# A change to a kernel

A Trainium2 kernel in Tile. Each change is traced through the code before it is run; then its result is given, and at the end why.

## The inputs

From the reference program:

~~~python
D_MODEL = 1024
BATCH = 1
SEQ = 512
DEPTH = 2
N_MIXERS = 2
N_HGRN_LAYERS = (DEPTH + 1) // 2
N_ATTN_LAYERS = DEPTH // 2
HGRN_EXPAND = 128
HGRN_HEADS = D_MODEL // HGRN_EXPAND
HGRN_HEAD_K = HGRN_EXPAND
HGRN_HEAD_V = D_MODEL // HGRN_HEADS
HGRN_CHUNK = 32
ATTN_HEAD_DIM = 64
ATTN_HEADS = D_MODEL // (2 * ATTN_HEAD_DIM)
ATTN_BLOCK = 128
ROPE_THETA = 10000.0
MOE_GROUPS = 4
MOE_EXPERTS_PER_GROUP = 8
MOE_EXPERTS = MOE_GROUPS * MOE_EXPERTS_PER_GROUP
MOE_TOP_K = 2
MOE_FF = D_MODEL // 2
MOE_BLOCK = 256
DEEPNORM_ALPHA = (2 * DEPTH) ** 0.25
DEEPNORM_BETA = (8 * DEPTH) ** -0.25
NORM_EPS = 1e-5
kernel_name = "hybrid_hgrn2_diffattn_hmoe_deepnorm"
_drawn_inputs = setup_inputs
def setup_inputs(seed: int = 0) -> dict:
    key = jax.random.key(seed)
    ks = jax.random.split(key, 24)
    D, F, E = D_MODEL, MOE_FF, MOE_EXPERTS
    nrm = lambda k, shape, s: jax.random.normal(k, shape, jnp.float32) * s
    hgrn_w_in = nrm(ks[6], (N_HGRN_LAYERS, D, 4 * D), D ** -0.5)
    hgrn_w_in = hgrn_w_in.at[:, :, 2 * D:3 * D].multiply(DEEPNORM_BETA)
    attn_w_in = nrm(ks[10], (N_ATTN_LAYERS, D, 3 * D), D ** -0.5)
    attn_w_in = attn_w_in.at[:, :, 2 * D:].multiply(DEEPNORM_BETA)
    return {
        "x": nrm(ks[0], (BATCH, SEQ, D), 1.0),
        "c": nrm(ks[1], (BATCH, D), 1.0),
        "ada_w": nrm(ks[2], (DEPTH, D, 6 * D), 0.5 * D ** -0.5),
        "ada_b": nrm(ks[3], (DEPTH, 6 * D), 0.02),
        "ln_g": 1.0 + nrm(ks[4], (DEPTH, 2, D), 0.02),
        "ln_b": nrm(ks[5], (DEPTH, 2, D), 0.02),
        "hgrn_w_in": hgrn_w_in,
        "hgrn_w_out": nrm(ks[7], (N_HGRN_LAYERS, D, D), DEEPNORM_BETA * D ** -0.5),
        "hgrn_lb": nrm(ks[8], (N_HGRN_LAYERS, HGRN_HEADS * HGRN_HEAD_K), 0.5),
        "hgrn_norm_w": 1.0 + nrm(ks[9], (N_HGRN_LAYERS, HGRN_HEAD_V), 0.02),
        "attn_w_in": attn_w_in,
        "attn_w_out": nrm(ks[11], (N_ATTN_LAYERS, D, D), DEEPNORM_BETA * D ** -0.5),
        "attn_lambda": nrm(ks[12], (N_ATTN_LAYERS, 4, ATTN_HEAD_DIM), 0.1),
        "attn_subln_w": 1.0 + nrm(ks[13], (N_ATTN_LAYERS, 2 * ATTN_HEAD_DIM), 0.02),
        "router_g_w": nrm(ks[14], (DEPTH, D, MOE_GROUPS), D ** -0.5),
        "router_g_b": nrm(ks[15], (DEPTH, MOE_GROUPS), 0.01),
        "router_e_w": nrm(ks[16], (DEPTH, D, E), D ** -0.5),
        "router_e_b": nrm(ks[17], (DEPTH, E), 0.01),
        "moe_w1": nrm(ks[18], (DEPTH, E, D, F), D ** -0.5),
        "moe_w3": nrm(ks[19], (DEPTH, E, D, F), D ** -0.5),
        "moe_w2": nrm(ks[20], (DEPTH, E, F, D), DEEPNORM_BETA * F ** -0.5),
    }
def setup_inputs(seed=0):
    import zlib
    import numpy as np
    out = dict(_drawn_inputs(seed))
    spreads = {}
    factors = {'ada_b': 4.767,
     'hgrn_norm_w': 146.846,
     'attn_lambda': 8.0,
     'attn_subln_w': 110.116,
     'router_g_b': 198.155,
     'router_e_b': 168.593}
    for name, (base, spread) in spreads.items():
        noise = np.random.default_rng([zlib.crc32(name.encode()), seed]).standard_normal(out[name].shape)
        drawn = base * np.exp(spread * noise) if base else spread * noise
        out[name] = __import__('jax').numpy.asarray(drawn.astype(out[name].dtype))
    for name, factor in factors.items():
        out[name] = (out[name] * factor).astype(out[name].dtype)
    return out
~~~

## The kernel

This version passes the check below. Parts that the changes do not touch are left out, as marked.

~~~python
import functools
import math
from contextlib import ExitStack
import concourse.bass as bass
import concourse.tile as tile
from concourse import mybir
from concourse._compat import with_exitstack
F32 = mybir.dt.float32
F32R = mybir.dt.float32r
BF16 = mybir.dt.bfloat16
I32 = mybir.dt.int32
U8 = mybir.dt.uint8
AF = mybir.ActivationFunctionType
OP = mybir.AluOpType
AX = mybir.AxisListType
PSUM = bass.MemoryType.PSUM
DRAM = bass.MemoryType.DRAM
D = 1024
S = 512
P = 128
NT = S // P
ND = D // P
FF = 512
NF = FF // P
NE = 32
NG = 4
NI = 39
NIP = 40
BIG = 3.0e38
MAGIC = 12582912.0
ALPHA = 4.0 ** 0.25
EPS = 1e-5
BLOB = (2 * ND * FF + NF * D)
NH = 8
LAMBDA_INIT = 0.8 - 0.6 * math.exp(-0.3)
class Ctx:
    pass
def make_consts(K):
    nc, pool = K.nc, K.consts
    K.ones_f = pool.tile([P, P], F32, name="ones_f")
    nc.vector.memset(K.ones_f, 1.0)
    K.jp = pool.tile([P, P], I32, name="jp")
    nc.gpsimd.iota(K.jp, pattern=[[1, P]], base=0, channel_multiplier=-1)
    K.ident = pool.tile([P, P], F32, name="ident")
    nc.vector.tensor_scalar(K.ident, K.jp, 0.0, None, op0=OP.is_equal)
    K.before = pool.tile([P, P], BF16, name="before")
    nc.vector.tensor_scalar(K.before, K.jp, 0.0, None, op0=OP.is_gt)
    K.ones_b = pool.tile([P, P], BF16, name="ones_b")
    nc.vector.memset(K.ones_b, 1.0)
    K.iota_f = pool.tile([P, P], F32, name="iota_f")
    nc.gpsimd.iota(K.iota_f, pattern=[[1, P]], base=0, channel_multiplier=0,
                   allow_small_or_imprecise_dtypes=True)
    K.iota_p = pool.tile([P, 1], F32, name="iota_p")
    nc.gpsimd.iota(K.iota_p, pattern=[[0, 1]], base=0, channel_multiplier=1,
                   allow_small_or_imprecise_dtypes=True)
    K.desc = pool.tile([P, NE], F32, name="desc")
    nc.gpsimd.iota(K.desc, pattern=[[-1, NE]], base=NE, channel_multiplier=0,
                   allow_small_or_imprecise_dtypes=True)
    K.tokm = pool.tile([P, 2, NT], F32, name="tokm")
    nc.gpsimd.iota(K.tokm, pattern=[[0, 2], [P, NT]], base=-1024, channel_multiplier=1,
                   allow_small_or_imprecise_dtypes=True)
    K.asgm = pool.tile([P, 2, NT], F32, name="asgm")
    nc.gpsimd.iota(K.asgm, pattern=[[1, 2], [2 * P, NT]], base=-4096, channel_multiplier=2,
                   allow_small_or_imprecise_dtypes=True)
def rsqrt(K, pool, out, v, n, table=False):
    nc = K.nc
    t = pool.tile([P, n], F32, name="rs_t", bufs=2)
# ... lines 68 to 74 left out
    for _ in range(1 if table else 3):
# ... lines 76 to 82 left out
def load_table(K, func):
    K.nc.scalar.activation(K.dummy[:, 1:2], K.dummy[:, 0:1], func)
def weave(main, *others):
    due = [0.0] * len(others)
    for _ in main:
        for i, (g, rate) in enumerate(others):
            due[i] += rate
            while due[i] >= 1.0:
                due[i] -= 1.0
                if next(g, "end") == "end":
                    due[i] = -1e9
def drain(*gens):
    for g in gens:
        for _ in g:
            pass
def alternate(*gens):
    live = list(gens)
    while live:
        for g in list(live):
            if next(g, "end") == "end":
                live.remove(g)
            else:
                yield
def chain(*gens):
    for g in gens:
        yield from g
class Stream:
    def __init__(self, K, blocks, hi=None, lo=None):
        self.K, self.todo, self.ready = K, [(b, j) for b in blocks for j in range(4)], []
        self.hi, self.lo = hi, lo
    def ahead(self, n):
        while len(self.ready) < n and self.todo:
            K, nc = self.K, self.K.nc
            blk, j = self.todo.pop(0)
            raw = K.stage.tile([P, 1024], F32, name="raw", bufs=12)
            nc.sync.dma_start(raw, blk[:, j * 1024:(j + 1) * 1024])
            if self.hi is None:
                hi = K.wp.tile([P, 2, 512], F32R, name="w_hi", bufs=4)
                lo = K.wp.tile([P, 2, 512], F32R, name="w_lo", bufs=4)
            else:
                hi, lo = self.hi[:, 2 * j:2 * j + 2, :], self.lo[:, 2 * j:2 * j + 2, :]
            raw2 = raw.rearrange("p (k n) -> p k n", k=2)
            nc.scalar.activation(hi, raw2, AF.Copy)
            K.lo_eng.tensor_tensor(lo, raw2, hi.bitcast(F32), OP.subtract)
            self.ready.append((hi, lo))
    def take(self):
        self.ahead(3)
        return self.ready.pop(0)
def wout(K, l):
    hi, lo = (K.wp.tile([P, ND, 512], F32R, name=n) for n in ("hh", "hl"))
    K.wout = [Stream(K, [K.w_out[l][0]], hi, lo), Stream(K, [K.w_out[l][1]])]
    for w in K.wout:
        for n in range(1, 5):
            K.lo_eng = K.nc.vector if n % 2 else K.nc.gpsimd
            w.ahead(n)
            yield
    K.lo_eng = K.nc.vector
def proj(K, st, psum, hh, hl, rows, done):
    nc = K.nc
    ps = [psum.tile([P, 512], F32, name=f"pj{i}") for i in range(4)]
    for j in range(4):
        hi, lo = st.take()
        for kk in range(2):
            k = 2 * j + kk
            for i in range(4):
                c = slice(i * P, (i + 1) * P)
                for n, (h, w) in enumerate(((hh, hi), (hl, hi), (hh, lo))):
                    b, e = (k == 0 and n == 0), (k == ND - 1 and n == 2)
                    if rows:
                        nc.tensor.matmul(ps[i], h[:, k, c], w[:, kk, :], start=b, stop=e)
                    else:
                        nc.tensor.matmul(ps[i], w[:, kk, c], h[:, k, :], start=b, stop=e)
                if i == 1 and K.later and k % 2:
                    K.later.pop(0)()
                if i % 2:
                    yield
    for i in range(4):
        done(i, ps[i])
    yield
def proj_rows(K, st, psum, hh, hl, done):
    nc = K.nc
    st.ahead(4)
    W = [st.ready.pop(0) for _ in range(4)]
    yield
    for t in range(NT):
        ps = psum.tile([P, 512], F32, name=f"pj{t}")
        c = slice(t * P, (t + 1) * P)
        for k in range(ND):
            hi, lo = W[k // 2]
            for n, (h, w) in enumerate(((hh, hi), (hl, hi), (hh, lo))):
                nc.tensor.matmul(ps, h[:, k, c], w[:, k % 2, :], start=(k == 0 and n == 0),
                                 stop=(k == ND - 1 and n == 2))
        yield
        done(t, ps)
def ada_half(K, l, s, pool):
    nc = K.nc
    acc = K.ap.tile([P, 512], F32, name="ada_acc", bufs=2)
    for j in range(4):
        w = K.stage.tile([P, 1024], F32, name="raw", bufs=12)
        nc.sync.dma_start(w, K.ada_w[l, s, :, j * 1024:(j + 1) * 1024])
        for i in range(2):
            k = 2 * j + i
            wk, c = w[:, i * 512:(i + 1) * 512], K.cond[:, k:k + 1]
            if pool:
                nc.scalar.activation(wk if k else acc, wk, AF.Copy, scale=c)
                if k:
                    nc.gpsimd.tensor_tensor(acc, acc, wk, OP.add)
            elif k:
                nc.vector.scalar_tensor_tensor(acc, wk, c, acc, op0=OP.mult, op1=OP.add)
            else:
                nc.vector.tensor_scalar(acc, wk, c, None, op0=OP.mult)
        if j < 3:
            yield
    return acc
def ada_cols_end(K, psum, tag, acc, l, v, h, out, plus):
    nc = K.nc
    s = 2 * v + h
    ps = psum.tile([P, 512], F32, name=tag)
    for c in range(4):
        nc.tensor.matmul(ps[:, c:c + 1], acc[:, c * P:(c + 1) * P], K.ones_f[:, 0:1], start=True, stop=True)
    nc.vector.scalar_tensor_tensor(out[:, 4 * h:4 * h + 4], ps[:, 0:4], plus,
                                   K.ada_bT[l][:, 4 * s:4 * s + 4], op0=OP.add, op1=OP.add)
def ada_cols_pe(K, psum, tag, l, v, h, out, plus):
    nc = K.nc
    s = 2 * v + h
    ps = psum.tile([P, 512], F32, name=tag)
    for j in range(4):
        w = K.stage.tile([P, 1024], F32, name="raw", bufs=12)
        nc.sync.dma_start(w, K.ada_w[l, s, :, j * 1024:(j + 1) * 1024])
        for i in range(2):
            k = 2 * j + i
            nc.tensor.matmul(ps[0:1, :], K.cond[:, k:k + 1], w[:, i * 512:(i + 1) * 512],
                             start=(k == 0), stop=(k == ND - 1))
        yield
    r = K.ap.tile([1, 512], F32, name="ada_b", bufs=2)
    nc.scalar.activation(r, ps[0:1, :], AF.Copy)
    ps = psum.tile([P, 512], F32, name=tag)
    for c in range(4):
        nc.tensor.matmul(ps[:, c:c + 1], r[:, c * P:(c + 1) * P], K.ones_f[0:1, 0:1], start=True, stop=True)
    nc.vector.scalar_tensor_tensor(out[:, 4 * h:4 * h + 4], ps[:, 0:4], plus,
                                   K.ada_bT[l][:, 4 * s:4 * s + 4], op0=OP.add, op1=OP.add)
    yield
def ada_row_end(K, psum, tag, acc, l, v, h, plus):
    nc = K.nc
    s = 2 * v + h
    b = K.ap.tile([1, 512], F32, name="ada_b", bufs=2)
    nc.sync.dma_start(b, K.ada_b[l:l + 1, s * 512:(s + 1) * 512])
    ps = psum.tile([P, 512], F32, name=tag)
    nc.tensor.matmul(ps[0:1, :], K.ones_f[:, 0:1], acc, start=True, stop=True)
    nc.vector.scalar_tensor_tensor(b, ps[0:1, :], plus, b, op0=OP.add, op1=OP.add)
    nc.gpsimd.dma_start(K.mod[l][v:v + 1, h * 512:(h + 1) * 512], b)
def ada(K, psum, tag, parts):
    last = None
    for i, (l, v, h, plus, out) in enumerate(parts):
        acc = yield from ada_half(K, l, 2 * v + h, i % 2)
        yield
        if last:
            last()
            yield
        if out is None:
            last = functools.partial(ada_row_end, K, psum, tag, acc, l, v, h, plus)
        else:
            last = functools.partial(ada_cols_end, K, psum, tag, acc, l, v, h, out, plus)
    last()
    yield
def hgrn(K, pool, psum, st, hh, hl, o):
    nc = K.nc
    lbv = pool.tile([P, 8 * 4], F32, name="lbv")
    nc.sync.dma_start(lbv[:, 0:8], K.hgrn_lb)
    e, r, lb, oml = (lbv[:, 8 * i:8 * i + 8] for i in range(4))
    z = pool.tile([P, 8], F32, name="lbz")
    nw = pool.tile([P, P], F32, name="nw")
    nc.sync.dma_start(nw, K.hgrn_norm.to_broadcast([P, P]))
    masks = pool.tile([P, 8, P], U8, name="masks")
    Ad = [pool.tile([P, 4, P], F32, name=f"Ad{i}") for i in range(2)]
    for a in Ad:
        nc.gpsimd.memset(a, 0.0)
    ss = pool.tile([P, NH, NT], F32, name="ss")
    rs = pool.tile([P, NH, NT], F32, name="rs")
    v = [pool.tile([P, NT, 512], F32, name=f"v{i}") for i in range(2)]
    qfk = {}
    def consts():
        nc.vector.tensor_tensor(z, e, e, OP.subtract)
        nc.scalar.activation(z, z, AF.Exp)
        nc.vector.reciprocal(r, z)
        nc.vector.tensor_tensor(z, z, r, OP.mult)
        nc.vector.tensor_tensor(lb, z, z, OP.subtract)
        nc.vector.tensor_scalar(oml, lb, -1.0, 1.0, op0=OP.mult, op1=OP.add)
        tmp = pool.tile([P, 512], F32, name="ada_acc", bufs=2).bitcast(I32)
        it, ip, xs, gt = (tmp[:, i * P:(i + 1) * P] for i in range(4))
        nc.gpsimd.iota(it, pattern=[[1, P]], base=0, channel_multiplier=0)
        nc.gpsimd.iota(ip, pattern=[[0, P]], base=0, channel_multiplier=1)
        nc.vector.tensor_tensor(xs, it, ip, OP.bitwise_xor)
        nc.vector.tensor_tensor(gt, it, ip, OP.is_gt)
        nc.vector.tensor_tensor(xs, xs, gt, OP.mult)
        for i in range(7):
            m = 1 << i
            nc.vector.tensor_scalar(gt, xs, float(2 * m), None, op0=OP.is_lt)
            nc.vector.scalar_tensor_tensor(masks[:, i, :], xs, float(m), gt, op0=OP.is_ge, op1=OP.mult)
        nc.vector.tensor_tensor(masks[:, 7, :], it, ip, OP.is_equal)
    def q_done(half):
        def f(i, ps):
            t = pool.tile([P, S], F32, name="q", bufs=6)
            nc.scalar.activation(t, ps, AF.Copy)
            qfk[4 * half + i] = [t]
        return f
    def z_done(half):
        def g(i, ps):
            h = 4 * half + i
            f = pool.tile([P, S], F32, name="f", bufs=4)
            k = pool.tile([P, S], F32, name="k", bufs=4)
            nc.scalar.activation(f, ps, AF.Sigmoid)
            nc.scalar.activation(k, ps, AF.Sigmoid, scale=-1.0)
            nc.vector.scalar_tensor_tensor(f, k, lb[:, h:h + 1], f, op0=OP.mult, op1=OP.add)
            nc.gpsimd.tensor_scalar(k, k, oml[:, h:h + 1], None, op0=OP.mult)
            qfk[h] += [f, k]
        return g
    def v_done(half):
        def g(t, ps):
            nc.scalar.activation(v[half][:, t, :], ps, AF.Copy)
        return g
    def scan(h):
        q, f, k = qfk[h]
        A = Ad[h % 2]
        def scores():
            return psum.tile([P, 4, P], F32, name="sc", bufs=2)
        sc = scores()
        for b in range(4):
            c = slice(b * P, (b + 1) * P)
            nc.tensor.matmul(sc[:, b, :], k[:, c], q[:, c], start=True, stop=True)
        nc.vector.tensor_tensor(q, q, f, OP.mult)
        nc.vector.copy_predicated(A, masks[:, 7, None, :].to_broadcast([P, 4, P]), sc)
        yield
        F = f
        Ao = pool.tile([P, 6, P], F32, name="Ao", bufs=2)
        for i in range(9):
# ... lines 319 to 321 left out
            if i < 7:
                n = P // (2 * m)
                qv = q.rearrange("p (b n w m) -> p b n w m", b=4, n=n, w=2)
                for b in range(4):
                    nc.tensor.matmul(sc[:, b, 0:64], k[:, b * P:(b + 1) * P], qv[:, b, :, 1, :],
                                     start=True, stop=True)
            elif i == 7:
                for b in range(2):
                    nc.tensor.matmul(sc[:, b, :], k[:, 2 * b * P:(2 * b + 1) * P],
                                     q[:, (2 * b + 1) * P:(2 * b + 2) * P], start=True, stop=True)
            else:
                for s in range(2):
                    nc.tensor.matmul(sc[:, 2 * s:2 * s + 2, :], k[:, s * P:(s + 1) * P], q[:, 2 * P:4 * P],
                                     start=True, stop=True)
            if i < 8:
                Fv = F.rearrange("p (b w) -> p b w", w=2)
                qw = q.rearrange("p (b w m) -> p b w m", b=nb, w=2)
                kw = k.rearrange("p (b w m) -> p b w m", b=nb, w=2)
                nc.vector.tensor_tensor(qw[:, :, 1, :], qw[:, :, 1, :],
                                        Fv[:, :, 0:1].to_broadcast([P, nb, m]), OP.mult)
                nc.vector.tensor_tensor(kw[:, :, 0, :], kw[:, :, 0, :],
                                        Fv[:, :, 1:2].to_broadcast([P, nb, m]), OP.mult)
                if i < 7:
                    F2 = pool.tile([P, nb], F32, name=f"F{i}", bufs=2)
                    nc.vector.tensor_tensor(F2, Fv[:, :, 0], Fv[:, :, 1], OP.mult)
                    F = F2
            if i < 7:
                mk = masks[:, i, :].rearrange("p (n w m) -> p n w m", n=n, w=2)[:, None, :, 1, :]
                ov = A.rearrange("p b (n w m) -> p b n w m", n=n, w=2)[:, :, :, 1, :]
                nc.vector.copy_predicated(ov, mk.to_broadcast([P, 4, n, m]),
                                          sc[:, :, 0:64].rearrange("p b (n m) -> p b n m", n=n))
            elif i == 7:
                nc.scalar.activation(Ao[:, 0:2, :], sc[:, 0:2, :], AF.Copy)
            else:
                nc.scalar.activation(Ao[:, 2:6, :], sc, AF.Copy)
            yield
        off = {(0, 1): 0, (2, 3): 1, (0, 2): 2, (0, 3): 3, (1, 2): 4, (1, 3): 5}
        po = psum.tile([P, NT, P], F32, name="po")
        vh, vc = v[h // 4], slice((h % 4) * P, (h % 4 + 1) * P)
        for t in range(NT):
            for s in range(t + 1):
                a = A[:, t, :] if s == t else Ao[:, off[s, t], :]
                nc.tensor.matmul(po[:, t, :], a, vh[:, s, vc], start=(s == 0), stop=(s == t))
        nc.vector.tensor_copy(o[:, :, h * P:(h + 1) * P], po)
        sq = pool.tile([P, P], F32, name="sq")
        for t in range(NT):
            nc.scalar.activation(sq, po[:, t, :], AF.Square, accum_out=ss[:, h, t:t + 1])
        yield
    def scans(half):
        for p in range(2):
            h = 4 * half + 2 * p
            yield from alternate(scan(h), scan(h + 1))
    gs = {}
    def g_done(half):
        def f(t, ps):
            g = v[0][:, t, :].rearrange("p (h v) -> p h v", h=4)
            pv = ps.rearrange("p (h v) -> p h v", h=4)
            nc.scalar.activation(g, pv, AF.Sigmoid)
            nc.vector.tensor_tensor(g, g, pv, OP.mult)
            nc.gpsimd.tensor_tensor(g, g, nw[:, None, :].to_broadcast([P, 4, P]), OP.mult)
            gs[half, t] = g
        return f
    def finish(h0, n, table=False):
        hs = slice(h0, h0 + n)
        sv, rv = (x[:, hs, :].rearrange("p h t -> p (h t)") for x in (ss, rs))
        nc.vector.tensor_scalar(sv, sv, 1.0 / P, EPS, op0=OP.mult, op1=OP.add)
        rsqrt(K, pool, rv, sv, n * NT, table)
        yield
        for t in range(NT):
            for h in range(h0, h0 + n):
                c = slice(h * P, (h + 1) * P)
                nc.vector.scalar_tensor_tensor(o[:, t, c], o[:, t, c], rs[:, h, t:t + 1],
                                               gs[h // 4, t][:, h % 4, :], op0=OP.mult, op1=OP.mult)
            yield
    def block(rows, done):
        return proj(K, st, psum, hh, hl, rows, done)
    mod = ada(K, psum, "ada", [(0, i, h, float(i == 4), None) for i in (2, 4, 3, 5) for h in range(2)]
              + [(1, i, h, float(i), K.h1s[1] if i else K.h1b[1]) for i in (0, 1) for h in range(2)])
    b0 = block(False, q_done(0))
    yield b0
    consts()
    attn_consts(K)
    weave(chain(b0, block(False, z_done(0)), block(True, v_done(0))), (mod, 0.75))
    s0 = scans(0)
    weave(chain(block(True, v_done(1)), block(False, q_done(1)), block(False, z_done(1))), (s0, 0.93), (mod, 0.4))
    drain(s0)
    s1 = scans(1)
    weave(block(True, g_done(0)), (s1, 1.25), (mod, 0.5))
    f0 = finish(0, 4)
    weave(block(True, g_done(1)), (s1, 1.25), (f0, 0.4), (mod, 0.5))
    drain(f0, mod)
    f1, w = finish(4, 2), wout(K, 0)
    weave(s1, (w, 0.6), (f1, 0.5))
    load_table(K, AF.Sqrt)
    drain(w, f1, finish(6, 2, True))
def attn_consts(K):
    nc, pool = K.nc, K.consts
    lp, pr = (K.ap.tile([P, 512], F32, name="ada_acc", bufs=2)[:, 0:256].rearrange("p (a b) -> p a b", a=4)
              for _ in range(2))
    nc.sync.dma_start(lp.rearrange("p a b -> p (a b)"), K.attn_lambda.to_broadcast([P, 256]))
    nc.vector.tensor_tensor(pr[:, 0:2, :], lp[:, 0:4:2, :], lp[:, 1:4:2, :], OP.mult)
    ls = pool.tile([P, 2], F32, name="ls")
    nc.vector.tensor_reduce(ls, pr[:, 0:2, :], AX.X, OP.add)
    nc.scalar.activation(ls, ls, AF.Exp)
    nlam = pool.tile([P, 1], F32, name="nlam")
    nc.vector.tensor_scalar(nlam, ls[:, 0:1], LAMBDA_INIT, None, op0=OP.add)
    nc.vector.tensor_tensor(nlam, ls[:, 1:2], nlam, OP.subtract)
    wn = pool.tile([P, P], F32, name="wn")
    nc.sync.dma_start(wn, K.attn_subln.to_broadcast([P, P]))
    nc.vector.tensor_scalar(wn, wn, 1.0 - LAMBDA_INIT, None, op0=OP.mult)
    cos = pool.tile([P, NT, 32], F32, name="cos")
    sin = pool.tile([P, NT, 32], F32, name="sin")
    nc.sync.dma_start(cos, K.rope[0])
    nc.sync.dma_start(sin, K.rope[1])
    ident_b = pool.tile([P, P], BF16, name="ident_b")
    nc.vector.tensor_copy(ident_b, K.ident)
    causal = pool.tile([P, P], BF16, name="causal")
    nc.vector.tensor_scalar(causal, K.jp, 0.0, -1e30, op0=OP.is_gt, op1=OP.mult)
    K.attn = nlam, wn, cos, sin, ident_b, causal
def attention(K, pool, psum, st, hh, hl, o):
    nc = K.nc
    nlam, wn, cos, sin, ident_b, causal = K.attn
    ss = pool.tile([P, NH, NT], F32, name="ss")
    rs = pool.tile([P, NH, NT], F32, name="rs")
    v = [pool.tile([P, NT, 512], F32, name=f"v{i}") for i in range(2)]
    T = {}
    def qk_done(name, half):
        def f(t, ps):
            if t == 0:
                T[name, half] = pool.tile([P, 4, S], F32, name=name, bufs=2)
            dst = T[name, half]
            pv = ps.rearrange("p (m w d) -> p m w d", m=8, w=2)
            tt = K.stage.tile([P, 1024], F32, name="raw", bufs=12)
            ta, tb = (tt[:, 512 * j:512 * j + 512].rearrange("p (m w d) -> p m w d", m=8, w=2) for j in range(2))
            for w in range(2):
                nc.vector.tensor_tensor(ta[:, :, w, :], pv[:, :, w, :],
                                        cos[:, t, None, :].to_broadcast([P, 8, 32]), OP.mult)
                nc.vector.tensor_tensor(tb[:, :, w, :], pv[:, :, 1 - w, :],
                                        sin[:, t, None, :].to_broadcast([P, 8, 32]), OP.mult)
                nc.gpsimd.tensor_tensor(ta[:, :, w, :], ta[:, :, w, :], tb[:, :, w, :],
                                        OP.add if w else OP.subtract)
            tf = tt[:, 0:512]
            def turn():
                tr = psum.tile([P, 4, P], F32, name="tr")
                for h in range(4):
                    nc.tensor.transpose(tr[:, h, :], tf[:, h * P:(h + 1) * P], K.ident)
                nc.scalar.activation(dst[:, :, t * P:(t + 1) * P], tr, AF.Copy)
            K.later.append(turn)
        return f
    def v_done(half):
        def f(t, ps):
            nc.scalar.activation(v[half][:, t, :], ps, AF.Copy)
        return f
    def heads(half, tags):
        qT, kT = T["qT", half], T["kT", half]
        units = [(4 * half + h, t) for h in range(4) for t in range(NT)]
        U = {}
        def score(u):
            h, t = units[u]
            n = (t + 1) * P
            sc = []
            for m in range(2):
                r = slice(64 * m, 64 * m + 64)
                x = psum.tile([P, S], F32, name=tags[(2 * u + m) % len(tags)])
                nc.tensor.matmul(x[:, 0:n], qT[r, h % 4, t * P:n], kT[r, h % 4, 0:n], start=True, stop=False)
                nc.tensor.matmul(x[:, t * P:n], ident_b, causal, start=False, stop=True)
                sc.append(x)
            U[u] = (h, t, n, sc)
        def probs(u):
            h, t, n, sc = U[u]
            z = pool.tile([P, 10], F32, name="st", bufs=4)
            mx, nm, l, c, cc = (z[:, 2 * j:2 * j + 2] for j in range(5))
            p = K.stage.tile([P, 1024], F32, name="raw", bufs=12).rearrange("p (m n) -> p m n", m=2)
            for m in range(2):
                nc.vector.tensor_reduce(mx[:, m:m + 1], sc[m][:, 0:n], AX.X, OP.max)
            nc.vector.tensor_scalar(nm, mx, -0.125, None, op0=OP.mult)
            for m in range(2):
                nc.scalar.activation(p[:, m, 0:n], sc[m][:, 0:n], AF.Exp, bias=nm[:, m:m + 1], scale=0.125,
                                     accum_out=l[:, m:m + 1])
            U[u] = (h, t, n, p, l, c, cc)
        def mix(u):
            h, t, n, p, l, c, cc = U[u]
            nc.vector.reciprocal(c, l)
            nc.vector.scalar_tensor_tensor(cc[:, 0:1], c[:, 1:2], nlam, l[:, 0:1], op0=OP.mult, op1=OP.mult)
            nc.vector.scalar_tensor_tensor(p[:, 0, 0:n], p[:, 1, 0:n], cc[:, 0:1], p[:, 0, 0:n],
                                           op0=OP.mult, op1=OP.add)
            tr = psum.tile([P, 4, P], F32, name="tr")
            for s in range(t + 1):
                nc.tensor.transpose(tr[:, s, :], p[:, 0, s * P:(s + 1) * P], K.ident)
            aT = pool.tile([P, 4, P], F32, name="aT", bufs=2)
            nc.scalar.activation(aT[:, 0:t + 1, :], tr[:, 0:t + 1, :], AF.Copy)
            U[u] = (h, t, c, aT)
        def av(u):
            h, t, c, aT = U.pop(u)
            po = psum.tile([P, S], F32, name="po")
            for s in range(t + 1):
                nc.tensor.matmul(po[:, 0:P], aT[:, s, :], v[half][:, s, (h % 4) * P:(h % 4 + 1) * P],
                                 start=(s == 0), stop=(s == t))
            nc.scalar.activation(o[:, t, h * P:(h + 1) * P], po[:, 0:P], AF.Copy, scale=c[:, 0:1])
            sq = pool.tile([P, P], F32, name="sq")
            nc.scalar.activation(sq, po[:, 0:P], AF.Square, scale=c[:, 0:1], accum_out=ss[:, h, t:t + 1])
        for u in range(len(units) + 2):
# ... lines 524 to 529 left out
            if 0 <= u - 2:
                av(u - 2)
            yield
    def finish(h0, n, table=False):
        hs = slice(h0, h0 + n)
        sv, rv = (x[:, hs, :].rearrange("p h t -> p (h t)") for x in (ss, rs))
        nc.vector.tensor_scalar(sv, sv, 1.0 / P, EPS, op0=OP.mult, op1=OP.add)
        rsqrt(K, pool, rv, sv, n * NT, table)
        yield
        for t in range(NT):
            for h in range(h0, h0 + n):
                c = slice(h * P, (h + 1) * P)
                nc.vector.scalar_tensor_tensor(o[:, t, c], o[:, t, c], rs[:, h, t:t + 1], wn,
                                               op0=OP.mult, op1=OP.mult)
            yield
    def block(done):
        return proj(K, st, psum, hh, hl, True, done)
    mod = ada(K, psum, "po", [(1, i, h, float(i == 4), None) for i in (2, 4, 3, 5) for h in range(2)])
    K.scratch = Ctx()
    K.scratch.lng, K.scratch.lnb = (v[1].rearrange("p t n -> p (t n)")[:, j * D:(j + 1) * D] for j in range(2))
    yield proj_rows(K, st, psum, hh, hl, qk_done("qT", 0))
    weave(chain(block(qk_done("kT", 0)), block(v_done(0))), (mod, 0.6), (K.rows, 0.3))
    drain(K.rows)
    s0 = heads(0, ["sc0", "sc1"])
    weave(chain(block(qk_done("qT", 1)), block(qk_done("kT", 1)), block(v_done(1))), (s0, 0.4), (mod, 0.6))
    drain(s0)
    drain(mod)
    s1 = heads(1, ["sc0", "sc1", "pj0", "pj1", "pj2", "pj3"])
    f0, f1, w = finish(0, 4), finish(4, 2), wout(K, 1)
    weave((next(s1) for _ in range(11)), (w, 0.5), (f0, 0.5))
    weave(s1, (w, 0.5), (f0, 0.5), (f1, 0.7))
    load_table(K, AF.Sqrt)
    drain(w, f0, f1, finish(6, 2, True))
def row_bcast(K, pool, name, src, t=None):
    t = pool.tile([P, D], F32, name=name) if t is None else t
    K.nc.sync.dma_start(t, src.to_broadcast([P, D]))
    return t
def norm_stats(K, pool, r):
    nc = K.nc
    bs = pool.tile([P, 2, 6], F32, name="bs", bufs=2)
    for h in range(2):
        nc.vector.bn_stats(bs[:, h, :], r[:, h * 512:(h + 1) * 512])
    mv = pool.tile([P, 4], F32, name="mv", bufs=2)
    nc.vector.bn_aggr(mv[:, 0:2], bs.rearrange("p a b -> p (a b)"))
    nc.vector.tensor_scalar(mv[:, 1:2], mv[:, 1:2], EPS, None, op0=OP.add)
    rsqrt(K, pool, mv[:, 2:3], mv[:, 1:2], 1, True)
    return mv
def mix_out(K, l, o, xsrc, ln_g, ln_b, wr, br, lg, h2d, xd):
    nc, tc = K.nc, K.tc
    with tc.tile_pool(name=f"mo{l}", bufs=1) as pool, tc.tile_pool(name=f"mop{l}", bufs=1, space=PSUM) as psum:
        g1, A1, B1 = (row_bcast(K, pool, n, K.mod[l][i:i + 1, :]) for n, i in (("g1", 2), ("A1", 4), ("B1", 3)))
        lng = row_bcast(K, pool, "lng", ln_g[l, 0:1, :])
        lnb = row_bcast(K, pool, "lnb", ln_b[l, 0:1, :])
        h2 = K.stage.tile([P, D], F32, name="raw", bufs=12)
# ... lines 584 to 586 left out
        lg_ps = psum.tile([P, NT, 64], F32, name="lg_ps")
        O, H = {}, {}
        def transposes(t):
            oh = pool.tile([P, ND, P], F32R, name="oh", bufs=2)
            ol = pool.tile([P, ND, P], F32R, name="ol", bufs=2)
            for half in range(2):
                tp = psum.tile([P, 4, P], F32, name="otp", bufs=2)
                for j in range(4):
                    k = half * 4 + j
                    nc.tensor.transpose(tp[:, j, :], o[:, t, k * P:(k + 1) * P], K.ident)
                c = slice(half * 4, half * 4 + 4)
                nc.scalar.activation(oh[:, c, :], tp, AF.Copy)
                nc.vector.tensor_tensor(ol[:, c, :], tp, oh[:, c, :].bitcast(F32), OP.subtract)
            O[t] = (oh, ol)
        def product(t):
            oh, ol = O.pop(t)
            xt, r = (K.stage.tile([P, D], F32, name="raw", bufs=12) for _ in range(2))
            nc.sync.dma_start(xt, xsrc[t * P:(t + 1) * P, :])
            for h in range(2):
                y = psum.tile([P, 512], F32, name=f"oy{h}")
                W = K.wout[h].ready
                for k in range(ND):
                    hi, lo = W[k // 2]
                    for n, (x, w) in enumerate(((oh, hi), (ol, hi), (oh, lo))):
                        nc.tensor.matmul(y, x[:, k, :], w[:, k % 2, :], start=(k == 0 and n == 0),
                                         stop=(k == ND - 1 and n == 2))
                c = slice(h * 512, (h + 1) * 512)
                nc.vector.tensor_tensor(r[:, c], y, g1[:, c], OP.mult)
                nc.vector.scalar_tensor_tensor(r[:, c], xt[:, c], ALPHA, r[:, c], op0=OP.mult, op1=OP.add)
            return r, xt
        def norm(t, r, xt):
            mv = norm_stats(K, pool, r)
            h2 = K.stage.tile([P, D], F32, name="raw", bufs=12)
# ... lines 620 to 630 left out
        def logits(t):
            h2 = H.pop(t)
            hT = pool.tile([P, ND, P], F32, name="hT")
            for half in range(2):
                tp = psum.tile([P, 4, P], F32, name="otp", bufs=2)
# ... lines 636 to 642 left out
            lt = psum.tile([36, P], F32, name="lt")
            for k in range(ND):
                nc.tensor.matmul(lt, wr[:, k, :], hT[:, k, :], start=(k == 0), stop=(k == ND - 1))
            ls = pool.tile([36, P], F32, name="lsb", bufs=2)
# ... lines 647 to 659 left out
class MoeOut:
    def __init__(self, K, pool, y2d, xd, g2):
        self.K, self.pool = K, pool
# ... lines 663 to 665 left out
        for t in range(NT):
            yv = y2d[t * 2 * P:(t + 1) * 2 * P, :].rearrange("(p k) d -> p k d", k=2)
            y = [K.stage.tile([P, D], F32, name="raw", bufs=12) for _ in range(2)]
# ... lines 669 to 676 left out
    def load(self, t, xd):
        self.x[t] = self.K.stage.tile([P, D], F32, name="raw", bufs=12)
        self.K.nc.sync.dma_start(self.x[t], xd[t * P:(t + 1) * P, :])
    def rows(self, t):
        y = self.y[t]
        self.K.nc.vector.scalar_tensor_tensor(y, self.x[t], ALPHA, y, op0=OP.mult, op1=OP.add)
        return y, norm_stats(self.K, self.pool, y)
def moe_route(K, T, l, lg, mp, yp, rp, early, fill):
    nc = K.nc
    def tile_(shape, name, dt=F32, tag=None):
        return mp.tile(shape, dt, name=name, tag=tag or f"r_{name}")
    G = lg[:, :, 0:NG]
    S1 = [P, NT]
    rt_ps = rp.tile([P, 512], F32, name="rt_ps")
# ... lines 691 to 694 left out
    def onehot(src, n, m, eq, cand, cm, out):
        nc.vector.tensor_reduce(m, src, AX.X, OP.max)
        nc.vector.tensor_tensor(eq, src, m[:, :, None].to_broadcast([P, NT, n]), OP.is_equal)
        nc.vector.tensor_tensor(cand, eq, K.desc[:, None, NE - n:].to_broadcast([P, NT, n]), OP.mult)
        nc.vector.tensor_reduce(cm, cand, AX.X, OP.max)
        nc.vector.tensor_tensor(out, cand, cm[:, :, None].to_broadcast([P, NT, n]), OP.is_equal)
# ... lines 701 to 708 left out
    M = tile_([P, 2, NT, NE], "M")
# ... lines 710 to 715 left out
    for t in range(NT):
        nc.tensor.matmul(cnt_ps, K.ones_b, M12[:, t, :], start=(t == 0), stop=(t == NT - 1))
    nc.tensor.matmul(rc_ps, K.before, M12, start=True, stop=False)
    for t in range(1, NT):
        nc.tensor.matmul(rc_ps[:, t:, :], K.ones_b, M12[:, 0:NT - t, :], start=False, stop=(t == NT - 1))
    nbv, ibase = tile_([P, NE], "nbv"), tile_([P, NE], "ibase")
    cs = [tile_([P, 16 + NE], f"cs{i}") for i in range(2)]
# ... lines 723 to 748 left out
    nc.vector.tensor_reduce(tt[:, 2:3], sc[3], AX.X, OP.add)
    nc.tensor.matmul(tt_ps, tt, K.ident[:, 0:NIP + 8], start=True, stop=True)
    nc.vector.tensor_copy(T.tab, tt_ps)
    nc.vector.tensor_copy(T.n, iend[0:1, NE - 1:NE])
# ... lines 753 to 769 left out
    NA = 2 * NT
    slot, item = tile_([P, NA], "slot"), tile_([P, NA], "item")
# ... lines 772 to 777 left out
    A = tile_([P, NA, NIP], "A")
# ... lines 779 to 781 left out
    B = yp.tile([P, D], F32, name="B", tag="yo0").rearrange("p (a n) -> p a n", a=NA)
# ... lines 783 to 785 left out
    AFD = yp.tile([P, D], F32, name="AFD", tag="yo1")[:, 0:NA * 3 * NIP]
    AFD = AFD.rearrange("p (a f i) -> p a f i", a=NA, f=3)
    def field(i, f):
        nc.vector.tensor_tensor(AFD[:, :, i, :], A,
                                f.rearrange("p k t -> p (k t)")[:, :, None].to_broadcast([P, NA, NIP]), OP.mult)
# ... lines 791 to 801 left out
def moe(K, l, lg, h2d, y2d, blob):
    nc, tc = K.nc, K.tc
    NC1, NCH = 8, 12
    T = Ctx()
    with tc.tile_pool(name=f"my{l}", bufs=1) as yp, tc.tile_pool(name=f"mx{l}", bufs=1) as mp, \
            tc.tile_pool(name=f"mxp{l}", bufs=1, space=PSUM) as pp:
        T.tab = mp.tile([4, NIP + 8], I32, name="tab")
        T.first = mp.tile([1, 1], I32, name="first")
        T.n = mp.tile([1, 1], I32, name="nitems")
        T.idx_t = mp.tile([P, NIP], I32, name="idx_t")
        T.idx_a = mp.tile([P, NIP], I32, name="idx_a")
        T.w = mp.tile([P, NIP], F32, name="w_it")
        raw = [K.stage.tile([P, 1024], F32, name="raw", bufs=12) for j in range(NCH)]
        wh = [mp.tile([P, 1024], F32R, name=f"wh{j}") for j in range(NCH)]
        wl = [mp.tile([P, 1024], F32R, name=f"wl{j}") for j in range(NCH)]
        xg = [mp.tile([P, D], F32, name=f"xg{j}") for j in range(2)]
        for x in xg:
            nc.gpsimd.memset(x, 0.0)
        cur = mp.tile([P, 1], I32, name="cur")
        xh = [mp.tile([P, ND, P], F32R, name=f"xh{j}") for j in range(2)]
        xl = [mp.tile([P, ND, P], F32R, name=f"xl{j}") for j in range(2)]
        s = mp.tile([P, FF], F32, name="s")
        g = mp.tile([P, FF], F32, name="g")
        gh = mp.tile([P, NF, P], F32R, name="gh")
        gl = mp.tile([P, NF, P], F32R, name="gl")
        tp = [pp.tile([P, 4, P], F32, name=f"tp{j}") for j in range(2)]
        a1 = pp.tile([P, FF], F32, name="a1")
        a3 = pp.tile([P, FF], F32, name="a3")
        pg = pp.tile([P, NF, P], F32, name="pg")
        y = [pp.tile([P, 512], F32, name=f"y{h}") for h in range(2)]
        def load(r, i, hi):
            return nc.sync.value_load(T.tab[r:r + 1, i:i + 1], min_val=0, max_val=hi)
        def fetch(e, more, chunks):
            for j in chunks:
                src = blob[bass.ds(e, 1), :, j * 1024:(j + 1) * 1024].rearrange("o p n -> (o p) n")
                if more is None:
                    nc.sync.dma_start(raw[j], src)
                else:
                    nc.sync.dma_start(raw[j], src, cond=(more == 1))
        def split(chunks, lo=None):
            for j in chunks:
                nc.scalar.activation(wh[j], raw[j], AF.Copy)
                (lo or nc.vector).tensor_tensor(wl[j], raw[j], wh[j].bitcast(F32), OP.subtract)
        def gather(i):
            nc.gpsimd.indirect_dma_start(
                out=xg[i % 2], out_offset=None, in_=h2d,
                in_offset=bass.IndirectOffsetOnAxis(ap=T.idx_t[:, i:i + 1], axis=0),
                bounds_check=S - 1, oob_is_err=False)
        def prep(i):
            for half in range(2):
                for j in range(4):
                    k = half * 4 + j
                    nc.tensor.transpose(tp[half][:, j, :], xg[i % 2][:, k * P:(k + 1) * P], K.ident)
                c = slice(half * 4, half * 4 + 4)
                h = xh[i % 2][:, c, :]
                nc.scalar.activation(h, tp[half], AF.Copy)
                nc.vector.tensor_tensor(xl[i % 2][:, c, :], tp[half], h.bitcast(F32), OP.subtract)
        def hidden(i):
            th, tl = xh[i % 2], xl[i % 2]
            for k in range(ND):
                for n, (x, w) in enumerate(((th, wh), (th, wl), (tl, wh))):
                    st, sp = (k == 0 and n == 0), (k == ND - 1 and n == 2)
                    nc.tensor.matmul(a1, x[:, k, :], w[k][:, 0:FF], start=st, stop=sp)
                    nc.tensor.matmul(a3, x[:, k, :], w[k][:, FF:2 * FF], start=st, stop=sp)
        def gate(i):
            nc.scalar.activation(s, a1, AF.Silu)
            nc.vector.scalar_tensor_tensor(g, s, T.w[:, i:i + 1], a3, op0=OP.mult, op1=OP.mult)
        def gate_t():
            for c in range(NF):
                nc.tensor.transpose(pg[:, c, :], g[:, c * P:(c + 1) * P], K.ident)
            nc.scalar.activation(gh, pg, AF.Copy)
            nc.vector.tensor_tensor(gl, pg, gh.bitcast(F32), OP.subtract)
        def down():
            for c in range(NF):
                j = NC1 + c
                for n, (x, w) in enumerate(((gh, wh), (gh, wl), (gl, wh))):
                    st, sp = (c == 0 and n == 0), (c == NF - 1 and n == 2)
                    for h in range(2):
                        nc.tensor.matmul(y[h], x[:, c, :], w[j][:, h * 512:(h + 1) * 512], start=st, stop=sp)
        def put(i, idx):
            o = yo[i % 2]
            nc.scalar.activation(o[:, 0:512], y[0], AF.Copy)
            nc.vector.tensor_copy(o[:, 512:1024], y[1])
            nc.gpsimd.indirect_dma_start(
                out=y2d, out_offset=bass.IndirectOffsetOnAxis(ap=idx, axis=0),
                in_=o, in_offset=None, bounds_check=2 * S - 1, oob_is_err=False)
        first, second = range(0, NC1), range(NC1, NCH)
        def early():
            fetch(load(0, 0, NE - 1), None, range(0, 5))
        moe_route(K, T, l, lg, mp, yp, pp, early, lambda: split(range(0, 3)))
        yo = [yp.tile([P, D], F32, name=f"yo{j}") for j in range(2)]
# ... lines 893 to 939 left out
def kernel_body(ctx, tc, x, cT, ada_w, ada_b, ada_bT, ln_g, ln_b, ln_gT, ln_bT, hgrn_w_in, hgrn_w_out,
# ... lines 941 to 944 left out
    K = Ctx()
    K.nc, K.tc = nc, tc
    K.ada_w, K.ada_b = ada_w, ada_b
    K.hgrn_lb, K.hgrn_norm = hgrn_lb, hgrn_norm
    K.attn_lambda, K.attn_subln, K.rope = attn_lambda, attn_subln, rope
    K.w_out = [hgrn_w_out, attn_w_out]
    K.later = []
    K.lo_eng = nc.vector
    K.consts = ctx.enter_context(tc.tile_pool(name="consts", bufs=1))
    K.stage = ctx.enter_context(tc.tile_pool(name="stage", bufs=1))
    dram = ctx.enter_context(tc.tile_pool(name="dram", bufs=1, space=DRAM))
    c = K.consts.tile([P, ND], F32, name="c")
    nc.sync.dma_start(c, cT)
    K.ada_bT = [K.consts.tile([P, 48], F32, name=f"ada_bT{l}") for l in range(2)]
    for l in range(2):
        nc.sync.dma_start(K.ada_bT[l], ada_bT[l])
    K.dummy = K.consts.tile([P, 2], F32, name="dummy")
    nc.vector.memset(K.dummy, 0.0)
    make_consts(K)
    K.cond = K.consts.tile([P, ND], F32, name="cond")
    nc.scalar.activation(K.cond, c, AF.Sigmoid)
    nc.vector.tensor_tensor(K.cond, K.cond, c, OP.mult)
    wr = [K.consts.tile([P, ND, 36], F32, name="wr") for l in range(2)]
    br = [K.consts.tile([P, 36], F32, name="br") for l in range(2)]
    K.h1s = [K.consts.tile([P, ND], F32, name=f"h1s{l}") for l in range(2)]
    K.h1b = [K.consts.tile([P, ND], F32, name=f"h1b{l}") for l in range(2)]
    g2 = [K.consts.tile([P, D], F32, name="g2") for l in range(2)]
    gT = K.consts.tile([P, 2, ND], F32, name="gT")
    nc.sync.dma_start(gT[:, 0, :], ln_gT)
    nc.sync.dma_start(gT[:, 1, :], ln_bT)
    lg = [K.consts.tile([P, NT, 36], F32, name="lg") for l in range(2)]
    K.mod = [dram.tile([6, D], F32, name=f"mod{l}") for l in range(2)]
    xd = [dram.tile([S, D], F32, name=f"xd{l}") for l in range(2)]
    x1d = dram.tile([S, D], F32, name="x1d")
    h2d = [dram.tile([S, D], F32, name=f"h2d{l}") for l in range(2)]
    y2d = [dram.tile([2 * S, D], F32, name=f"y2d{l}") for l in range(2)]
    def fill0(psum, st, hh, hl, o, b0):
        a, b = K.h1s[0], K.h1b[0]
        def turn(k):
            tp = psum.tile([P, S], F32, name="sc", bufs=2)
            for t in range(NT):
                nc.tensor.transpose(tp[:, t * P:(t + 1) * P], o[:, t, k * P:(k + 1) * P], K.ident)
            h = K.ap.tile([P, S], F32, name="ada_acc", bufs=2)
            nc.scalar.activation(h, tp, AF.Identity, bias=b[:, k:k + 1], scale=a[:, k:k + 1])
            nc.scalar.activation(hh[:, k, :], h, AF.Copy)
            nc.vector.tensor_tensor(hl[:, k, :], h, hh[:, k, :].bitcast(F32), OP.subtract)
        for half in range(2):
# ... lines 992 to 996 left out
            for k in range(4 * half, 4 * half + 4):
                turn(k)
                if half == 0 and k:
                    next(b0), next(b0)
            yield
    def fill1(psum, st, hh, hl, o, b0):
        with tc.tile_pool(name="xin1", bufs=1) as xp:
# ... lines 1004 to 1010 left out
            R = {}
            def rows(t):
                R[t], mv = out.rows(t)
                nc.vector.scalar_tensor_tensor(mv[:, 3:4], mv[:, 0:1], -1.0, mv[:, 2:3], op0=OP.mult, op1=OP.mult)
                R[t] = R[t], mv
            def norm(t):
                r, mv = R.pop(t)
                nc.scalar.activation(o[:, t, :], r, AF.Identity, bias=mv[:, 3:4], scale=mv[:, 2:3])
            def turn(t):
                c = slice(t * P, (t + 1) * P)
                for half in range(2):
                    tp = psum.tile([P, 4, P], F32, name=f"sc{half}")
                    h = K.ap.tile([P, 4, P], F32, name="aT", bufs=2)
# ... lines 1024 to 1034 left out
            norm(0)
            next(b0)
            for t in range(NT):
                if t + 1 < NT:
                    rows(t + 1)
                turn(t)
                next(b0)
                if t + 1 < NT:
                    norm(t + 1)
            drain(b0)
        lng = row_bcast(K, None, None, ln_g[0, 1:2, :], K.scratch.lng)
        lnb = row_bcast(K, None, None, ln_b[0, 1:2, :], K.scratch.lnb)
        def rows():
            for t in range(NT):
                x1 = K.stage.tile([P, D], F32, name="raw", bufs=12)
                nc.gpsimd.tensor_tensor(x1, o[:, t, :], lng, OP.mult)
                yield
                nc.gpsimd.tensor_tensor(x1, x1, lnb, OP.add)
                nc.gpsimd.dma_start(x1d[t * P:(t + 1) * P, :], x1)
                yield
        K.rows = rows()
    blocks = [[hgrn_w_in[i] for i in (0, 2, 4, 5, 1, 3, 6, 7)], [attn_w_in[i] for i in (0, 2, 4, 1, 3, 5)]]
    def layer(l):
        with tc.tile_pool(name=f"lp{l}", bufs=1) as lp, tc.tile_pool(name=f"wp{l}", bufs=1) as wp:
            K.wp = wp
            o = lp.tile([P, NT, D], F32, name="o")
            st = Stream(K, blocks[l])
            hh = wp.tile([P, ND, S], F32R, name="hh")
            hl = wp.tile([P, ND, S], F32R, name="hl")
            with tc.tile_pool(name=f"mix{l}", bufs=1) as pool, \
                    tc.tile_pool(name=f"mixp{l}", bufs=1, space=PSUM) as psum:
                K.ap = pool
                g = (attention if l else hgrn)(K, pool, psum, st, hh, hl, o)
                b0 = next(g)
                if l:
                    fill1(psum, st, hh, hl, o, b0)
                else:
                    drain(fill0(psum, st, hh, hl, o, b0))
                nc.sync.dma_start(wr[l], router_w[l])
                nc.sync.dma_start(br[l], router_b[l:l + 1, :].to_broadcast([P, 36]))
                drain(g)
                row_bcast(K, None, None, K.mod[l][5:6, :], g2[l])
            mix_out(K, l, o, x1d if l else x, ln_g, ln_b, wr[l], br[l], lg[l], h2d[l], xd[l])
        moe(K, l, lg[l], h2d[l], y2d[l], blob[l])
    layer(0)
    layer(1)
    with tc.tile_pool(name="fin", bufs=1) as fp:
# ... lines 1082 to 1093 left out
    def cols(w, n):
        return np.ascontiguousarray(
            w.reshape(ND, P, n, 512).transpose(2, 1, 0, 3).reshape(n, P, ND * 512))
# ... lines 1097 to 1129 left out
def kernel(**inputs):
    import numpy as _np
    import concourse.bacc as _bacc
    import concourse.tile as _tile
    from concourse import mybir as _mybir
    from concourse.bass_utils import run_bass_kernel_spmd as _run
    nc = _bacc.Bacc("TRN2", target_bir_lowering=False, num_devices=1)
    arrays, args = {}, []
    for name, a in _arrange(inputs).items():
        arrays[f"in_{name}_dram"] = a
        args.append(nc.dram_tensor(f"in_{name}_dram", a.shape, _mybir.dt.from_np(a.dtype), kind="ExternalInput").ap())
    dt = _mybir.dt.from_np(_np.dtype("float32"))
    args.append(nc.dram_tensor("out_0_dram", (S, D), dt, kind="ExternalOutput").ap())
# ... lines 1143 to 1147 left out
~~~

## The check

Each version is built for the chip and then run in the instruction-level simulator with its race detector on. The run must end, and the outputs must be finite and agree with the reference within bounds. A version can fail by a data race, a semaphore race, a deadlock, NaN or inf, wrong values, a read of memory that it has not written, or a refusal by the build. The simulator fills memory that was never written with NaN and refuses most reads of bytes that still belong to an earlier tile. Tile gives a tile its slot at its first write; tiles of one tag take their slots in the order in which the code first writes them, while other ready work may be reordered; a deadlock over slots is found when the kernel is built. The race detector takes semaphore waits and drains, with what follows from them, as order. Queue order serves between TensorE's matmuls and transposes, except in the row-tile case below; on another engine it does not order a compute instruction's write after an earlier compute instruction's read, whatever the distance. It also counts as data races, when nothing orders them, two engines on one PSUM bank and 32-partition quadrant, reads included; two matmuls from different row tiles of one tiling mode into one bank and quadrant; and two Pool instructions in which different Q7 cores both read or both write the same 16 partitions, the cores being counted from each operand's start partition. A wait on an engine's compute instruction covers its earlier compute instructions. Most reads of SBUF or PSUM bytes last written under another tensor's name are refused, padding included.

## Change 1, to the kernel above

~~~diff
--- before.py
+++ after.py
@@ -234,7 +234,7 @@
 def ada(K, psum, tag, parts):
     last = None
     for i, (l, v, h, plus, out) in enumerate(parts):
-        acc = yield from ada_half(K, l, 2 * v + h, i % 2)
+        acc = yield from ada_half(K, l, 2 * v + h, l == 0 and i % 2)
         yield
         if last:
             last()
@@ -398,10 +398,10 @@
     mod = ada(K, psum, "ada", [(0, i, h, float(i == 4), None) for i in (2, 4, 3, 5) for h in range(2)]
               + [(1, i, h, float(i), K.h1s[1] if i else K.h1b[1]) for i in (0, 1) for h in range(2)])
     b0 = block(False, q_done(0))
+    consts()
     yield b0
-    consts()
+    weave(chain(b0, block(False, z_done(0)), block(True, v_done(0))), (mod, 0.75))
     attn_consts(K)
-    weave(chain(b0, block(False, z_done(0)), block(True, v_done(0))), (mod, 0.75))
     s0 = scans(0)
     weave(chain(block(True, v_done(1)), block(False, q_done(1)), block(False, z_done(1))), (s0, 0.93), (mod, 0.4))
     drain(s0)
~~~

### Trace

1. Hunk 1: in `ada`, the last argument of `ada_half` becomes `l == 0 and i % 2`. This touches the engine that fills `ada_acc` and the `raw` staging tiles for l = 1 parts.
   Hunk 2: `consts()` moves ahead of `yield b0` (`lbv`, `z`, `masks`, one `ada_acc` tile). `attn_consts(K)` moves behind the first `weave` (two `ada_acc` tiles and constants in `K.consts`).

2. Hunk 1, operands. For l = 0 the value is still `i % 2`. For l = 1 it is `False`, so k = 0 runs `nc.vector.tensor_scalar(acc, wk, c, ...)` and k = 1..7 run `scalar_tensor_tensor(acc, wk, c, acc, ...)`. `wk` is [128, 512] and `c` is [128, 1], all fp32 in SBUF at partition 0. Even parts already take this form. k = 0 writes all 512 columns before any read. The sum is the same apart from rounding. `wk` is now only read, so the in-place ScalarE write and the Pool add go away. Tile derives the waits from the accesses, and the branch is closed by `tensor_scalar` at k = 0.

3. `consts()` early: are its operands there? `lbv`, `e, r, lb, oml`, `z` and `masks` are all created above it, and `lbv[:, 0:8]` has its DMA there. `z` is written by the subtract before Exp. The layer sets `K.ap = pool` before calling `hgrn`, and `consts` uses `pool` itself. `K.ones_f` and `K.ident` are not needed. `it` and `ip` are written by iota, then `xs` and `gt` from them.

4. Its slot: `tmp` is now the first `ada_acc` tile. Its last reader is the `masks[:, 7]` compare, already traced before `next(g)` returns. The `h` tiles of `fill0`'s `turn` follow in the two slots; none feeds `consts`, so `tmp` frees itself. `lb` and `oml` are read first in `z_done`, inside the weave after `yield b0`. The move closes.

5. `attn_consts` late: who reads its results? `K.attn` is unpacked only in `attention`, in layer 1. `causal` reads `K.jp` and `ident_b` reads `K.ident`, both in `consts`, which stays open. `K.ap` is still the layer 0 pool. `lp` is filled over all 256 columns, and only `pr[:, 0:2, :]` is written and read. No unwritten read.

6. What is live in `ada_acc` (bufs=2) at that point? `proj` yields 16 + 1 = 17 times. The printed part of `fill0` takes six steps of `b0` (k = 1, 2, 3, two each), leaving 11; some `fill0` lines are left out. Main yields are then 11 + 17 + 17 = 45, so `mod` is stepped floor(33.75) = 33 times. Part 0 has yields 1–4; part p has 5p to 5p+4. Yield 33 is in part 6, after its `ada_half` and before `last()` of part 5. So acc5 and acc6 are both complete, and both still await their matmul.

7. Does this deadlock? First writes in tag order are acc5, acc6, `lp`, `pr`, acc7. `lp`'s DMA waits for acc5, whose remaining reader is the matmul in `ada_row_end` for part 5. That matmul needs acc5, `ones_f` and a PSUM `ada` slot; its `ada_b` and `mod` accesses do not touch `lp`. It comes later in the code but is ready, and ready work may pass a blocked first write on another engine.

8. `pr` waits for acc6. Its `ada_row_end` is traced after `ada_half` of part 7, but consumes only acc6 and the next `ada` bank, freed by part 5's `scalar_tensor_tensor`. acc7 is not among its inputs. So: row end 5, `lp`; row end 6, `pr`; `tensor_reduce` frees both; then acc7, acc8.

9. Can other slots close a loop? Part 7's raw tiles wait on acc7 and hold up to four of 12 `raw` slots. Stream raws free through `hi`/`lo` and matmuls, independent of `lp`. Row ends 5 and 6 use no `raw` tile. `ada_b` has two slots, freed by the DMA to `K.mod`. The graph has no cycle, though it leans on reordering, unlike the earlier placement.

10. Other reorder effects: each part's row still goes to its own half-row of `K.mod`, and later readers are tracked by Tile. The l = 1 parts of `attention` use PSUM tag `po` as before, only with acc made on VectorE. No tile grows.

11. Weighing: the riskiest access is the first write of `lp` with both `ada_acc` slots held. It is released by `nc.tensor.matmul(ps[0:1, :], K.ones_f[:, 0:1], acc, ...)`, which depends on neither `lp` nor `pr`. Everything else closes, so a pass is forecast, with a slot deadlock at build as the remaining risk.

Verdict before the run: it passes the check (chance of passing: 64 in 100).

### Result

The version deadlocked.

~~~text
DeadlockException: Deadlock detected!
Tile ada_acc_945 (needed by I-947, InstTensorTensor from kernel.py::422) is waiting for a slot of tag 'ada_acc' (without tag= or offset=, a tile's tag is its name) of pool 'mix0' (bufs=2); all of that tag's slots are held by ada_acc_893, ada_acc_944.
Tile raw_1383 (needed by I-1384, InstDMACopy from kernel.py::182) is waiting for a slot of tag 'raw' (without tag= or offset=, a tile's tag is its name) of pool 'stage' (bufs=12); all of that tag's slots are held by raw_1030, raw_1054, raw_1107, raw_1113, raw_1151, raw_1189, raw_1211, raw_1279, raw_1302, raw_1330, raw_1344, raw_969.
If the tiles on a line above must be live at the same time, raise bufs= for their tag or give some of them another tag.
  line 1143, in kernel: with _tile.TileContext(nc) as tc:
~~~

## Trying a fix

I-947 is the first write of `pr` (ada_acc_945), the `tensor_tensor` in `attn_consts`. Its slots hold ada_acc_944, which is `lp`, and ada_acc_893, evidently part 6's accumulator. Both `last()` calls that end parts 5 and 6 are traced after `attn_consts`. `lp` got part 5's slot. Part 6's matmul needs the `ada` bank, which part 5's VectorE `scalar_tensor_tensor` frees; that fits VectorE being held at I-947 with later work behind it, so the wait closes. raw_1383, the DMA of `ada_half`, likely follows: Stream raws await their VectorE subtract. The second hunk's late `attn_consts` set this off. `lp` and `pr` need space outside `ada_acc`: one `raw` tile serves, since the printed users before it have their last reads traced earlier, and the late placement stays.

~~~diff
--- before.py
+++ after.py
@@ -417,6 +417,6 @@
 def attn_consts(K):
     nc, pool = K.nc, K.consts
-    lp, pr = (K.ap.tile([P, 512], F32, name="ada_acc", bufs=2)[:, 0:256].rearrange("p (a b) -> p a b", a=4)
-              for _ in range(2))
+    lt = K.stage.tile([P, 1024], F32, name="raw", bufs=12)
+    lp, pr = (lt[:, j * 256:(j + 1) * 256].rearrange("p (a b) -> p a b", a=4) for j in range(2))
     nc.sync.dma_start(lp.rearrange("p a b -> p (a b)"), K.attn_lambda.to_broadcast([P, 256]))
     nc.vector.tensor_tensor(pr[:, 0:2, :], lp[:, 0:4:2, :], lp[:, 1:4:2, :], OP.mult)
~~~

`pr` now shares the slot that `lp` already owns, so I-947 waits for no slot, and `ada_acc` again alternates only between parts whose row ends are traced before the next reuse. The 256-column halves are disjoint, and each byte read is written first. `raw` keeps 12 slots and its size, so space does not grow. The risk left is a hidden fault in the all-VectorE parts of layer 1, which the build had not reached; even parts already use that form. Chance of passing: 86 in 100.

The patched version passed the check.

The run confirms that taking `lp` and `pr` out of `ada_acc` clears the deadlock for the check; nothing was run on a chip. Both hunks of the change stay, at the price of one `raw` slot held for a while. Part 6 rests on a step count through left-out `fill0` lines. "alternates only between parts" is too strong: `tmp` in `consts` and `h` in `turn` share that tag earlier. The message names the blocked write and the two holders; that VectorE was held behind that write is inferred. A tag of their own with two slots would avoid the wait too, but it was not run and its space was not checked.

## Why change 1 failed

The rule that decides the case is Tile's: a tile takes its slot at its first write, and that write waits while the tag's slots are all held. This kernel enters `tc.manual_schedule()` in a line left out of the print, so each engine issues in the written order: work traced later on the same engine, though ready, cannot pass that write. Before the change, `attn_consts(K)` stood ahead of the weave that starts `mod`, so no part of `ada` held an accumulator then.

On a chip. The build stops while the instructions are being ordered, so no program exists and nothing reaches a chip.

The trace in hindsight. Steps 7 and 8 reached the right place. Step 7's close for `lp` held: the message lists its tile among the holders. Its "ready work may pass a blocked first write" did not carry over to `pr`, because the release there needs a VectorE instruction traced after the write of `pr`, and `tc.manual_schedule()` keeps the written order on each engine. Step 8 closed `pr` wrongly: it wrote "freed by part 5's `scalar_tensor_tensor`" without noting that this is a VectorE instruction traced after the write of `pr`.

Step 9's "independent of `lp`" is unsupported: `K.lo_eng` is `nc.vector`, so later Stream subtracts share that engine. Its "no cycle" holds only if the reordering that it "leans on" takes place, and the deadlock shows that it did not. Its "up to four" `raw` slots is right for part 7, but the step took the other slots to free; the message shows all twelve held.

Two slips decided nothing: step 4 has `lb` read first in `z_done`, though `consts` itself reads it to make `oml`, and step 8 has `tensor_reduce` free both tiles, though the last reader of `lp` is the `tensor_tensor` before it. Step 6's 33 steps recount correctly, but only if the left-out `fill0` lines step `b0` no further. Step 11 called the first write of `lp` the riskiest access and said that everything else closes; the access that blocked was the first write of `pr`. The patched version passed with the rest of the change in place, so the run showed no second fault.

To carry over. When code that allocates from a shared tag moves past a `weave`, list the tiles that a suspended generator still holds and where their last readers are traced. Under `tc.manual_schedule()`, if a release needs an instruction traced later on the same engine as the blocked write, treat it as a likely slot deadlock and do not count on reordering.
